# A change to a kernel

A Trainium2 kernel in raw Bass. Each change is traced through the code before it is run; then its result is given, and at the end why.

## The inputs

From the reference program:

~~~python
D_MODEL = 1024
BATCH = 1
SEQ = 256
DEPTH = 2
HEAD_DIM = 64
ROPE_THETA = 10000.0
A_HEADS = 8
A_CONFIGS = ((128, 1), (512, 4), (2048, 16))
B_HEADS = 8
B_KV_HEADS = 2
B_WINDOW = 128
C_HEADS = 8
IDX_HEADS = 8
IDX_DIM = 64
TOPK_MAX = 256
QUERY_BLOCK = 128
BAND_BLOCK = 128
D_FF = 2816
LN_EPS = 1e-5
DN_ALPHA = (2 * DEPTH) ** 0.25
DN_BETA = (8 * DEPTH) ** -0.25
A_W = A_HEADS * HEAD_DIM
B_QW = B_HEADS * HEAD_DIM
B_KW = B_KV_HEADS * HEAD_DIM
C_W = C_HEADS * HEAD_DIM
IN_SIZES = (A_W, A_W, A_W,
            B_QW, B_KW, B_KW,
            C_W, HEAD_DIM, HEAD_DIM,
            IDX_HEADS * IDX_DIM, IDX_DIM, IDX_HEADS,
            D_MODEL, D_MODEL, D_MODEL)
D_IN = sum(IN_SIZES)
D_ATTN = D_MODEL // 2
ATTN_HEADS = D_ATTN // HEAD_DIM
Q_BLOCK = 128
D_CONV = D_MODEL // 4
CONV_K = 3
D_POOL = D_MODEL // 4
POOL_WINDOWS = (2, 4, 8, 16)
POOL_GROUPS = len(POOL_WINDOWS)
POOL_GROUP_DIM = D_POOL // POOL_GROUPS
POOL_OUT_DIM = D_MODEL // POOL_GROUPS
def setup_inputs(seed=0):
    out = dict(first_inputs(seed))
    for name, value in second_inputs(seed + 1).items():
        if name != "x":
            out[name + "_2"] = value
    return out
def setup_inputs(seed=0):
    import zlib
    import numpy as np
    out = dict(_drawn_inputs(seed))
    spreads = {}
    factors = {'sink_b': 8.0, 'q_norm_g_2': 8.0, 'k_norm_g_2': 8.0, 'norm_ffn_g_2': 2.988}
    for name, (base, spread) in spreads.items():
        noise = np.random.default_rng([zlib.crc32(name.encode()), seed]).standard_normal(out[name].shape)
        drawn = base * np.exp(spread * noise) if base else spread * noise
        out[name] = __import__('jax').numpy.asarray(drawn.astype(out[name].dtype))
    for name, factor in factors.items():
        out[name] = (out[name] * factor).astype(out[name].dtype)
    return out
~~~

## The kernel

This version passes the check below. Parts that the changes do not touch are left out, as marked.

~~~python
from contextlib import ExitStack
import numpy as np
import concourse.bass as bass
from concourse import mybir
F32 = mybir.dt.float32
F32R = mybir.dt.float32r
I32 = mybir.dt.int32
ALU = mybir.AluOpType
ACT = mybir.ActivationFunctionType
AX = mybir.AxisListType.X
P = 128
SEQ, DM, LAYERS = 256, 1024, 2
TT = SEQ // P
# ... lines 14 to 16 left out
DFF = 2816
PANEL = 512
FJ = DFF // 256
# ... lines 20 to 32 left out
CHUNKS = {"ffn": 3 * FJ, "mix1": 36, "mix2": 30}
# ... lines 34 to 41 left out
def two_pi_parts():
    rest, parts = 2 * np.pi, []
    for _ in range(4):
        step = 2.0 ** (np.floor(np.log2(rest)) - 7)
        part = np.floor(rest / step) * step
# ... lines 47 to 68 left out
def build_program(nc, d, out):
    with ExitStack() as ctx:
        def sem(name):
            return ctx.enter_context(nc.semaphore(name))
        def sb(name, shape, dt=F32, scope=ctx):
            return scope.enter_context(nc.sbuf_tensor(name, shape, dt))
        def bank(name):
            return ctx.enter_context(nc.psum_tensor(name, [P, PANEL], F32))
        A = [bank("bankA0"), bank("bankA1")]
        O = [bank(f"bankO{i}") for i in range(4)]
        T = [bank("bankT0"), bank("bankT1")]
# ... lines 80 to 83 left out
        with ExitStack() as down:
            hT_hi = sb("hT_hi", [P, 2, SEQ], F32R, scope=down)
            hT_lo = sb("hT_lo", [P, 2, SEQ], F32R, scope=down)
            last_hi = sb("last_hi", [P, 2, SEQ], F32R, scope=down)
            last_lo = sb("last_lo", [P, 2, SEQ], F32R, scope=down)
# ... lines 89 to 112 left out
        oT_hi["A"] = sb("oT_hiA", [P, 4, SEQ], F32R)
        oT_lo["A"] = sb("oT_loA", [P, 4, SEQ], F32R)
# ... lines 115 to 201 left out
        h_ready = sem("h_ready")
        hT_psum = sem("hT_psum")
        hT_hi_done = sem("hT_hi_done")
# ... lines 205 to 309 left out
        def act_split(act, ph, g, i, n=CH, used=None):
            act.wait_ge(raw_loaded[i % RING], loaded(g, i))
            wait_slot(act, ph, i, used)
            act.activation(cut(W_HI[slot(ph, i)], n), cut(w_raw[:, i % RING, :], n), ACT.Copy).then_inc(hi_done, 1)
# ... lines 314 to 319 left out
        def act_part(act, i):
# ... lines 321 to 325 left out
            act.activation(W_HI[slot(0, h)][:, lo:hi], w_raw[:, h, lo:hi], ACT.Copy).then_inc(part_hi if i in EARLY_PARTS else hi_done, 1)
# ... lines 327 to 342 left out
        def pe_part(pe, at, dst, tok, k0, nk, first, last, hiT, loT, n=PANEL, col=0, pitch=PANEL):
# ... lines 344 to 352 left out
        def pe_transposes(pe, ph, tok, half):
# ... lines 354 to 357 left out
            for q in range(4):
                kt = 4 * half + q
                mm = pe.transpose(T[half][:, q * P:(q + 1) * P], buf[:, tok, kt * P:(kt + 1) * P], ident)
# ... lines 361 to 368 left out
        def pe_first_panel(pe, ph, g, banks, ready, n=PANEL):
            for tok in range(TT):
                for h in range(2):
                    by_part = ph == 0 and tok == 0
                    pe.wait_ge(xT_lo_done, ph * 4 + (2 * tok + h + 1))
                    if by_part and h == 0:
                        for t in range(2):
                            pe.wait_ge(part_lo, t + 1)
                            pe_part(pe, slot(ph, h), banks[tok], tok, t, 1, t == 0, False, xT_hi, xT_lo, n, col=t * PANEL)
                    else:
                        if by_part:
                            pe.wait_ge(part_lo, 3)
                        else:
                            pe.wait_ge(lo_done, chunk_no(g, h) + RING)
                        pe_part(pe, slot(ph, h), banks[tok], tok, 4 * h, 2, h == 0, False, xT_hi, xT_lo, n)
                    if tok == 0 and h == 1:
                        if ph == PH2:
                            keep_busy(pe, 12)
                        pe_transposes(pe, ph, 1, 0)
                    if by_part:
                        pe.wait_ge(lo_done, chunk_no(g, h) + RING)
                    mm = pe_part(pe, slot(ph, h), banks[tok], tok, 4 * h + 2, 2, False, h == 1, xT_hi, xT_lo, n, col=2 * PANEL)
                    if tok == 1:
                        mm.then_inc(chunk_used, 1)
                    elif h == 1:
                        mm.then_inc(ready, 1)
                if tok == 0:
                    pe_transposes(pe, ph, 1, 1)
        def act_xT(act, ph, tok, halves=(0, 1)):
            for half in halves:
                act.wait_ge(xT_psum, ph * 4 + (2 * tok + half + 1))
                act.activation(xT_hi[:, 4 * half:4 * half + 4, tok * P:(tok + 1) * P],
                               T[half].rearrange("p (k c) -> p k c", k=4), ACT.Copy).then_inc(xT_hi_done, 1)
        def dve_xT(dve, ph, tok, halves=(0, 1)):
            for half in halves:
                dve.wait_ge(xT_hi_done, ph * 4 + (2 * tok + half + 1))
                o = (slice(None), slice(4 * half, 4 * half + 4), slice(tok * P, (tok + 1) * P))
                dve.tensor_tensor(xT_lo[o], T[half].rearrange("p (k c) -> p k c", k=4),
                                  xT_hi[o].bitcast(F32), ALU.subtract).then_inc(xT_lo_done, 1)
        def sp_ffn(sp, ph, w_in, w_out, after_first=None):
            g = G[ph]
            def load_in(gg, i, k, h):
                v = w_raw[:, i % RING, :].rearrange("p (t s c) -> p t s c", t=4, s=2)
                sp_chunk(sp, gg, i, [(v[:, :, s, :], w_in[h, :, :, s, bass.ds(k * 256, 256)]) for s in range(2)])
            def load_out(gg, i, k):
                v = w_raw[:, i % RING, :].rearrange("p (t c) -> p t c", t=2)
                sp_chunk(sp, gg, i, [(v[:, t, :], w_out[bass.ds(k * 256 + t * P, P), :]) for t in range(2)])
            if after_first is None:
                load_in(g, 0, 0, 0)
                load_in(g, 1, 0, 1)
            else:
                after_first([w_raw[:, h, :].rearrange("p (t s c) -> p t s c", t=4, s=2) for h in range(2)],
                            [w_in[h, :, :, :, 0:256] for h in range(2)])
            load_in(g, 2, 1, 0)
            load_in(g, 3, 1, 1)
            load_out(g, 4, 0)
            if ph == 0:
                sp.dma_start(wide[:, P + HD:], d["c_wide"][:, P + HD:]).then_inc(masks_loaded, 16)
            if ph < PH2:
                sp_gain_bias(sp, ph, d["ln_g"][ph // 3, ph % 3, :], d["ln_b"][ph // 3, ph % 3, :])
            if ph < LAST and PHASES[ph + 1] == "mix2":
                sp.wait_ge(x_ready, ph * 4 + 4)
                sp.dma_start(mix_gain[:], d["norm_mix_g_2"][(ph + 1 - PH2) // 2].partition_broadcast(P)).then_inc(gain_loaded, 16)
            with sp.Fori(1, FJ - 1) as j:
                load_in(g + j, 2, j + 1, 0)
                load_in(g + j, 3, j + 1, 1)
                load_out(g + j, 4, j)
            load_out(g, 32, FJ - 1)
        H_STEPS = 2 * FJ
        HT_STEPS = FJ + 1
        def pe_ffn(pe, ph):
            g, f = G[ph], FFNS.index(ph)
            def down_half(i, tok, n, first, last, hi, lo):
                return pe_part(pe, slot(ph, i), O[2 * tok + n], tok, 0, 2, first, last, hi, lo, col=n * PANEL, pitch=DM)
            def down(i, tok, first, last, hi, lo):
                for n in range(2):
                    mm = down_half(i, tok, n, first, last, hi, lo)
                return mm
            def gate_up_half(gg, i, h):
                pe.wait_ge(lo_done, chunk_no(gg, i + h) + RING)
                for tok in range(TT):
                    mm = pe_part(pe, slot(ph, i + h), A[tok], tok, 4 * h, 4, h == 0, h == 1, xT_hi, xT_lo)
                    if h == 1 and tok == 0:
                        mm.then_inc(gu_ready, 1)
                mm.then_inc(chunk_used, 2 if i + h == 29 else 1)
            def gate_up(gg, i):
                for h in range(2):
                    gate_up_half(gg, i, h)
            def h_transposes(k, toks=range(TT)):
                for tok in toks:
                    pe.wait_ge(h_ready, f * H_STEPS + (2 * k + tok + 1))
                    for t in range(2):
                        mm = pe.transpose(T[0][:, (2 * t + tok) * P:(2 * t + tok + 1) * P],
                                          h_sb[:, tok * 256 + t * P:tok * 256 + (t + 1) * P], ident)
                mm.then_inc(hT_psum, 1)
            def hT_made(count):
                pe.wait_ge(hT_lo_done, f * HT_STEPS + count)
            pe_first_panel(pe, ph, g, O[0:2], gu_ready)
            gate_up_half(g, 2, 0)
            h_transposes(0)
            gate_up_half(g, 2, 1)
            hT_made(1)
            pe.wait_ge(lo_done, chunk_no(g, 4) + RING)
            for tok in range(TT):
                mm = down(4, tok, True, False, hT_hi, hT_lo)
            mm.then_inc(chunk_used, 1)
            with pe.Fori(1, FJ - 4) as j:
                h_transposes(j)
                gate_up(g + j, 2)
                hT_made(j + 1)
                pe.wait_ge(lo_done, chunk_no(g + j, 4) + RING)
                for tok in range(TT):
                    mm = down(4, tok, False, False, hT_hi, hT_lo)
                mm.then_inc(chunk_used, 1)
            h_transposes(FJ - 4)
            gate_up(g, 23)
            hT_made(FJ - 3)
            pe.wait_ge(lo_done, chunk_no(g, 25) + RING)
            for tok in range(TT):
                mm = down(25, tok, False, False, hT_hi, hT_lo)
            mm.then_inc(chunk_used, 1)
            h_transposes(FJ - 3)
            gate_up(g, 26)
            hT_made(FJ - 2)
            pe.wait_ge(lo_done, chunk_no(g, 28) + RING)
            down(28, 0, False, False, hT_hi, hT_lo)
            h_transposes(FJ - 2)
            gate_up(g, 29)
            hT_made(FJ - 1)
# ... lines 498 to 508 stand in the diff
            down_half(32, 1, 0, False, True, last_hi, last_lo).then_inc(acc_ready, 1)
            if ph + 1 != PH2:
                next_transposes(pe, ph, 0)
            down_half(32, 1, 1, False, True, last_hi, last_lo).then_inc(chunk_used, 1)
            if ph + 1 == PH2:
                next_transposes(pe, ph, 0)
            next_transposes(pe, ph, 1)
        def hT_cols(buf, tok):
            return buf.rearrange("p (k c) -> p k c", k=2)[:, :, tok * P:(tok + 1) * P]
        def act_ffn(act, ph, prefetch, before_last=None):
            g, f = G[ph], FFNS.index(ph)
            def tanh(k, banks, gg, i):
                for tok in range(TT):
                    if tok == 0:
                        act.wait_ge(gu_ready, f * FJ + (k + 1))
                    else:
                        act.wait_ge(chunk_used, chunk_no(gg, i) + RING)
                    if banks is A:
                        act.wait_ge(h_ready, f * H_STEPS + (2 * k + tok - 1))
                    act.activation(th_sb[:, tok * 256:(tok + 1) * 256], banks[tok][:, 0:256], ACT.Tanh,
                                   scale=0.5).then_inc(th_ready, 1)
            def hT(k, dst):
                act.wait_ge(hT_psum, f * HT_STEPS + (k + 1))
                act.activation(dst[:], T[0].rearrange("p (k c) -> p k c", k=2), ACT.Copy).then_inc(hT_hi_done, 1)
            def last_hT(tok):
                act.wait_ge(hT_psum, f * HT_STEPS + (FJ + tok))
                act.activation(last_hi[:, :, tok * P:(tok + 1) * P], hT_cols(T[0], tok), ACT.Copy).then_inc(hT_hi_done, 1)
            tanh(0, O, g, 1)
            act_split(act, ph, g, 4)
            hT(0, hT_hi)
            act_split(act, ph, g, 5)
            tanh(1, A, g, 3)
            act_split(act, ph, g, 6)
            hT(1, hT_hi)
            with act.Fori(1, FJ - 4) as j:
                act_split(act, ph, g + j, 4, used=chunk_no(g + j, 4))
                act_split(act, ph, g + j, 5, used=chunk_no(g + j, 5))
                tanh(j + 1, A, g + j, 3)
                act_split(act, ph, g + j, 6, used=chunk_no(g + j, 6))
                hT(j + 1, hT_hi)
            act_split(act, ph, g, 25)
            act_split(act, ph, g, 26)
            tanh(FJ - 3, A, g, 24)
            act_split(act, ph, g, 27)
            hT(FJ - 3, hT_hi)
            if before_last is not None:
                before_last()
            act_split(act, ph, g, 28)
            act_split(act, ph, g, 29)
            tanh(FJ - 2, A, g, 27)
            act_split(act, ph, g, 30)
            hT(FJ - 2, mid_hi)
            act_split(act, ph, g, 31)
            act_split(act, ph, g, 32)
            prefetch(0)
            tanh(FJ - 1, A, g, 30)
            last_hT(0)
            prefetch(1)
# ... lines 567 to 574 stand in the diff
                    dve.scalar_tensor_tensor(th_sb[:, c], th_sb[:, c], 1.0, banks[tok][:, 0:256], ALU.add,
                                             ALU.mult).then_inc(t1_done, 1)
                    dve.wait_ge(t1_done, n)
                    dve.scalar_tensor_tensor(h_sb[:, c], th_sb[:, c], h_scale, banks[tok][:, 256:512], ALU.mult,
                                             ALU.mult).then_inc(h_ready, 1)
            def hT(k, hi, lo):
                dve.wait_ge(hT_hi_done, f * HT_STEPS + (k + 1))
                dve.tensor_tensor(lo[:], T[0].rearrange("p (k c) -> p k c", k=2), hi[:].bitcast(F32),
                                  ALU.subtract).then_inc(hT_lo_done, 1)
            def last_hT(tok):
                dve.wait_ge(hT_hi_done, f * HT_STEPS + (FJ + tok))
                c = slice(tok * P, (tok + 1) * P)
                dve.tensor_tensor(last_lo[:, :, c], hT_cols(T[0], tok), last_hi[:, :, c].bitcast(F32),
                                  ALU.subtract).then_inc(hT_lo_done, 1)
            dve_split(dve, ph, g, 2)
            dve_split(dve, ph, g, 3)
            step(0, O)
            dve_split(dve, ph, g, 4)
            hT(0, hT_hi, hT_lo)
            dve_split(dve, ph, g, 5)
            step(1, A)
            dve_split(dve, ph, g, 6)
            hT(1, hT_hi, hT_lo)
            if angles is not None:
                angles[0](dve)
            with dve.Fori(1, FJ - 4) as j:
                dve_split(dve, ph, g + j, 4)
                dve_split(dve, ph, g + j, 5)
                step(j + 1, A)
                dve_split(dve, ph, g + j, 6)
                hT(j + 1, hT_hi, hT_lo)
            dve_split(dve, ph, g, 25)
            dve_split(dve, ph, g, 26)
            step(FJ - 3, A)
            if angles is not None:
                angles[1](dve)
            dve_split(dve, ph, g, 27)
            hT(FJ - 3, hT_hi, hT_lo)
            dve_split(dve, ph, g, 28)
            dve_split(dve, ph, g, 29)
            step(FJ - 2, A)
            dve_split(dve, ph, g, 30)
            hT(FJ - 2, mid_hi, mid_lo)
# ... lines 618 to 628 stand in the diff
            return FFN_BANKS if PHASES[ph] == "ffn" else MIX_BANKS
        def wait_bank(dve, ph, tok, n):
            ends = BASE[ph + 1] + RING
            if tok == 0:
                dve.wait_ge(acc_ready, ACC_BEFORE[ph] + n + 1)
            elif n == 1:
                dve.wait_ge(chunk_used, ends)
            elif PHASES[ph] == "ffn":
                dve.wait_ge(acc_ready, ACC_BEFORE[ph] + 3)
            else:
                dve.wait_ge(chunk_used, ends - 1)
        def ln_add(dve, ph, tok, n):
            wait_bank(dve, ph, tok, n)
            xs = x[:, tok, n * PANEL:(n + 1) * PANEL]
            dve.scalar_tensor_tensor(xs, xs, DN_ALPHA, banks_of(ph)[tok][n][:, :], ALU.mult,
                                     ALU.add).then_inc(ln_step[tok], 1)
        def ln_stats(dve, ph, tok, n):
            dve.wait_ge(ln_step[tok], ph * LN_STEPS + 2 * n + 1)
            dve.bn_stats(stats[:, tok, n, :], x[:, tok, n * PANEL:(n + 1) * PANEL]).then_inc(ln_step[tok], 1)
        def ln_sum(dve, ph, tok, n):
            ln_add(dve, ph, tok, n)
            ln_stats(dve, ph, tok, n)
        def ln_variance(dve, ph, tok):
            dve.wait_ge(ln_step[tok], ph * LN_STEPS + 4)
            dve.bn_aggr(mean_var[:, tok, :], stats[:, tok, :, :].rearrange("p a b -> p (a b)")).then_inc(ln_step[tok], 1)
            dve.wait_ge(ln_step[tok], ph * LN_STEPS + 5)
            dve.tensor_scalar(var_eps[:, tok, 0:1], mean_var[:, tok, 1:2], LN_EPS, None, ALU.add).then_inc(var_ready, 1)
        def ln_apply(dve, ph, tok, rstd_no):
            dve.wait_ge(gb_loaded, ph * 32 + 32)
            for n in range(2):
                c = slice(n * PANEL, (n + 1) * PANEL)
                dve.scalar_tensor_tensor(x[:, tok, c], x[:, tok, c], mean_var[:, tok, 0:1], gb[:, 0, c],
                                         ALU.subtract, ALU.mult).then_inc(ln_step[tok], 1)
                if n == 0:
                    dve.wait_ge(rstd_ready, rstd_no)
                dve.wait_ge(ln_step[tok], ph * LN_STEPS + 6 + n)
                dve.scalar_tensor_tensor(x[:, tok, c], x[:, tok, c], rstd[:, tok, 0:1], gb[:, 1, c],
                                         ALU.mult, ALU.add).then_inc(x_ready, 1)
        def pool_rstd(pool, no, tok):
            pool.wait_ge(var_ready, no)
            pool.tensor_tensor(rstd[:, tok, 0:1], var_eps[:, tok, 0:1], minus_half[:, 0:1], ALU.pow).then_inc(rstd_ready, 1)
        def sp_gain_bias(sp, ph, gain, bias):
            sp.wait_ge(x_ready, ph * 4 + 4)
            sp.dma_start(gb[:, 0, :], gain.partition_broadcast(P)).then_inc(gb_loaded, 16)
            sp.dma_start(gb[:, 1, :], bias.partition_broadcast(P)).then_inc(gb_loaded, 16)
        SMALL = [O[2], O[3], T[0], T[1]]
        ROPES = 6
        jobs1 = [("rope", 0, t) for t in range(TT)]
        jobs1 += [("rope", 1, t) for t in range(TT)]
        jobs1 += [("index", u) for u in range(6)]
        jobs1 += [("rope", 2, t) for t in range(TT)]
        jobs1 += [("rope", 3, t) for t in range(TT)]
        jobs1 += [("score", "B", u) for u in range(6)]
        jobs1 += [("rope", 4, t) for t in range(TT)]
        def value_jobs(n):
            return [("pT", n, 0), ("pT", n, 1), ("pT", n, 2), ("pT", n, 3), ("oT", n, 0), ("pT", n, 4), ("pT", n, 5),
                    ("oT", n, 1)]
        jobs1 += value_jobs("B")
        jobs1 += [("score", "C", u) for u in range(6)] + value_jobs("C")
        jobs1 += [("rope", 5, t) for t in range(TT)]
        jobs1 += [("score", "A", u) for u in range(6)] + value_jobs("A")
        jobs1 += [("mT", n, t) for n in range(2) for t in range(TT)]
        ORDER = "BCA"
        BRANCH_PANELS = [(13 + i, "BCA"[i % 3], i // 3) for i in range(6)]
        Q_OF = {"A": qa_T, "B": qb_T, "C": qc_T}
        UNITS = [(0, (0, 2, 4, 6)), (0, (1, 3, 5, 7)), (1, (0, 2)), (1, (1, 3)), (1, (4, 6)), (1, (5, 7))]
        def of_unit(ap, heads):
            return ap[:, heads[0]:heads[-1] + 1:2]
        def m_banks(i):
            return A if i % 2 == 0 else O[0:2]
        def panel_chunk(i):
            return 2 * i + 1 if i < 13 else 26 + i - 13
        M1 = Mixer("m1_", jobs1, ORDER, 19, panel_chunk, {(i, 0): i + 1 for i in range(19)})
        jobs2 = [("f",)] + [("qk", 0, t) for t in range(TT)] + [("qk", 1, t) for t in range(TT)] + [("c",), ("cT",)]
        jobs2 += [("score", "D", u) for u in range(6)] + value_jobs("D")
        jobs2 += [("mT", n, t) for n in range(2) for t in range(TT)]
        POOL_CHUNK, CONV_CHUNK, ATTN_CHUNK, WO_CHUNK = 18, 19, 24, 26
        def panel_chunk2(i):
            later = {9: POOL_CHUNK, 10: POOL_CHUNK, 11: CONV_CHUNK, 12: CONV_CHUNK, 13: 21, 14: 23,
                     15: ATTN_CHUNK, 16: ATTN_CHUNK + 1}
# ... lines 709 to 744 left out
        def pe_common(pe, M, ph, l, ml):
# ... lines 746 to 774 left out
            def values(n):
                for u, (tile, heads) in enumerate(UNITS):
# ... lines 777 to 781 left out
                    if u in (3, 5):
                        tile = u // 5
                        b, dst = take(("oT", n, tile))
                        for pair in range(HEADS // 2):
# ... lines 786 to 789 left out
                            for kk in range(tile + 1):
                                for parity in range(2):
                                    h = 2 * pair + parity
                                    v = {"A": va[:, kk, h * 64:h * 64 + 64], "D": va[:, kk, h * 64:h * 64 + 64],
# ... lines 794 to 850 left out
        def pe_mix1(pe, ph, l):
# ... lines 852 to 855 left out
            def rope_transposes(r, toks=range(TT)):
                for tok in toks:
# ... lines 858 to 862 left out
            def scores(kind, n, pairs):
                for first in pairs:
# ... lines 865 to 867 left out
                    for at in range(len(evens)):
                        for parity, (b, dst) in enumerate(pair):
# ... lines 870 to 872 left out
                            k = {None: kx_T[half, 3, 0:keys], "C": kx_T[half, 2, 0:keys],
                                 "B": kx_T[half, h // 4, 0:keys], "A": ka_T[half, h // 2, 0:keys]}[n]
# ... lines 875 to 878 left out
            pe_first_panel(pe, ph, g, A, M.panel_ready, MISC_W)
# ... lines 880 to 920 left out
            scores("score", "A", (0, 2))
            panel_part(10, 0, 0, 0, 2)
            scores("score", "A", (4,))
# ... lines 924 to 928 left out
            values("A")
# ... lines 930 to 940 left out
        def act_common(act, M, ph, l):
# ... lines 942 to 968 left out
            def p_transposed(n):
                for u, (tile, heads) in enumerate(UNITS):
                    b, src = ready(("pT", n, u))
                    c = u % 4 * PANEL
                    act.activation(pT[:, c:c + PANEL], src[:, :], ACT.Copy).then_inc(M.w_free[b], 1)
            def o_split(n):
                for tok in range(TT):
                    b, src = ready(("oT", n, tok))
                    act.activation(oT_hi[n][:, :, tok * P:(tok + 1) * P], src.rearrange("p (k c) -> p k c", k=4),
                                   ACT.Copy).then_inc(M.split_hi, 1)
# ... lines 979 to 984 left out
            def merged_hi(half):
                for tok in range(TT):
                    b, src = ready(("mT", half, tok))
                    act.activation(xT_hi[:, 4 * half:4 * half + 4, tok * P:(tok + 1) * P],
                                   src.rearrange("p (k c) -> p k c", k=4), ACT.Copy, scale=0.5).then_inc(M.split_hi, 1)
            return ready, panel_wait, splits, exps, p_transposed, o_split, gate, merged_hi
        def act_mix1(act, ph, l, prefetch):
# ... lines 992 to 994 left out
            def to_q_raw(r):
                for tok in range(TT):
# ... lines 997 to 999 left out
                    act.activation(q_raw[:, tok, :], m_banks(r)[tok][:, :], ACT.Copy).then_inc(M.m_free[r % 2][tok], 1)
            for tok in range(TT):
                panel_wait(0, tok)
                act.activation(misc[:, tok, :], A[tok][:, 0:MISC_W], ACT.Copy).then_inc(M.m_free[0][tok], 1)
# ... lines 1004 to 1023 left out
            for tok in range(TT):
                panel_wait(6, tok)
                act.activation(va[:, tok, :], A[tok][:, :], ACT.Copy).then_inc(M.m_free[0][tok], 1)
# ... lines 1027 to 1039 left out
            exps("A")
            splits(11)
            gate(10, 3)
            p_transposed("A")
            splits(12)
            gate(11, 4)
            o_split("A")
# ... lines 1047 to 1054 left out
            prefetch(0)
            merged_hi(1)
            prefetch(1)
# ... lines 1058 to 1108 left out
        def dve_common(dve, M, ph, l, ml):
# ... lines 1110 to 1147 left out
            def merge(i, gate, half, sums, toks=range(TT)):
                for tok in toks:
# ... lines 1150 to 1156 left out
            def merged_lo(half, toks=range(TT)):
                for tok in toks:
# ... lines 1159 to 1164 left out
        def dve_mix1(dve, ph, l, prefetch):
# ... lines 1166 to 1174 left out
            step = [0]
            def stepped(ins):
                step[0] += 1
                ins.then_inc(acc_step, 1)
            def stepped_wait():
                dve.wait_ge(acc_step, l * ACC_STEPS + step[0])
# ... lines 1181 to 1196 left out
            def stepped_before(back):
                dve.wait_ge(acc_step, l * ACC_STEPS + step[0] - back)
# ... lines 1199 to 1219 left out
            def logits(n, between={}):
# ... lines 1221 to 1223 left out
                for u, (tile, heads) in enumerate(UNITS):
# ... lines 1225 to 1228 left out
                    m = {"A": mask_a[:, SEQ - keys:SEQ], "B": mask_b[:, SEQ - keys:SEQ],
# ... lines 1230 to 1276 left out
            logits("A")
            normalise("A")
            splits(11)
            splits(12)
            o_split("A")
# ... lines 1282 to 1291 left out
            prefetch(0)
            merged_lo(1, (1,))
            prefetch(1)
# ... lines 1295 to 1356 left out
        def pe_mix2(pe, ph, l):
# ... lines 1358 to 1362 left out
            def qk_transposes(r, toks=range(TT)):
                for tok in toks:
# ... lines 1365 to 1449 left out
            pe_first_panel(pe, ph, g, A, M.panel_ready)
# ... lines 1451 to 1479 left out
        def act_mix2(act, ph, l, prefetch):
# ... lines 1481 to 1483 left out
            def staged(r):
                for tok in range(TT):
# ... lines 1486 to 1488 left out
                    act.activation(q_raw[:, tok, :], m_banks(r)[tok][:, :], ACT.Copy)
                    act.activation(S_sb[:, 2 * r + tok, :], m_banks(r)[tok][:, :], ACT.Square).then_inc(M.m_free[r % 2][tok], 1)
            act.wait_ge(small_loaded, l * (16 * (SMALL_LOADS)) + 16 * (SMALL_LOADS))
            act.activation(wf[:, :, 0:HEADS], wf_raw[:], ACT.Copy).then_inc(wf_hi_done, 1)
# ... lines 1493 to 1500 left out
            for tok in range(TT):
                panel_wait(2, tok)
                act.activation(va[:, tok, :], A[tok][:, :], ACT.Copy).then_inc(M.m_free[0][tok], 1)
            splits(4)
            for bank_no, dst in enumerate((cx_sb, cb_sb)):
                panel_wait(3, bank_no)
                act.activation(dst, m_banks(3)[bank_no].rearrange("p (c s) -> p c s", c=2), ACT.Copy).then_inc(M.m_free[1][bank_no], 1)
# ... lines 1508 to 1511 left out
            act.activation(u_pad[:, :, LAG:], A[1].rearrange("p (c s) -> p c s", c=2), ACT.Copy).then_inc(M.m_free[0][1], 1)
# ... lines 1513 to 1516 left out
            act.activation(conv_hi[:], tmp[:].rearrange("p (c s) -> p c s", c=2), ACT.Copy).then_inc(conv_hi_done, 1)
# ... lines 1518 to 1521 left out
            act.activation(pool_hi[:], window_d[:], ACT.Copy).then_inc(pool_hi_done, 1)
# ... lines 1523 to 1539 left out
            prefetch(0)
            prefetch(1)
# ... lines 1542 to 1598 left out
        def dve_mix2(dve, ph, l, prefetch):
# ... lines 1600 to 1611 left out
            def transposed(r, toks=range(TT)):
                for tok in toks:
# ... lines 1614 to 1656 left out
            def convolve():
# ... lines 1658 to 1661 left out
                dve.tensor_tensor(z_pad[:, :, 2:], A[0].rearrange("p (c s) -> p c s", c=2), cx_sb,
# ... lines 1663 to 1732 left out
            prefetch(0)
# ... lines 1734 to 1875 left out
        def _(act):
# ... lines 1877 to 1886 left out
            for ph, kind in enumerate(PHASES):
                def prefetch(h, ph=ph):
                    act_first_split(act, ph + 1, h)
                if kind == "ffn":
                    act_ffn(act, ph, prefetch, (lambda: act_tables(act)) if ph == 0 else None)
                else:
                    if kind == "mix1":
                        act_mix1(act, ph, ph // 3, prefetch)
                    else:
                        act_mix2(act, ph, (ph - PH2) // 2, prefetch)
# ... lines 1897 to 1899 left out
        def _(dve):
# ... lines 1901 to 1908 left out
            for ph, kind in enumerate(PHASES):
                def prefetch(h, ph=ph):
                    dve_first_split(dve, ph + 1, h)
                if kind == "ffn":
                    dve_ffn(dve, ph, 0.25 if ph < PH2 else 0.5, prefetch, (dve_angles, dve_angles_end) if ph == 0 else None)
                else:
                    if kind == "mix1":
                        dve_mix1(dve, ph, ph // 3, prefetch)
                    else:
                        dve_mix2(dve, ph, (ph - PH2) // 2, prefetch)
# ... lines 1919 to 1964 left out
~~~

## The check

Each version is built for the chip and then run in the instruction-level simulator with its race detector on. The run must end, and the outputs must be finite and agree with the reference within bounds. A version can fail by a data race, a semaphore race, a deadlock, NaN or inf, wrong values, a read of memory that it has not written, or a refusal by the build. The simulator fills memory that was never written with NaN and refuses most reads of bytes that still belong to an earlier tile.

## Change 1, to the kernel above

~~~diff
--- before.py
+++ after.py
@@ -498,11 +498,11 @@
             h_transposes(FJ - 1, (0,))
             pe.wait_ge(lo_done, chunk_no(g, 31) + RING)
             down(31, 0, False, False, mid_hi, mid_lo)
+            h_transposes(FJ - 1, (1,))
             hT_made(FJ)
             pe.wait_ge(lo_done, chunk_no(g, 32) + RING)
             for n in range(2):
                 down_half(32, 0, n, False, True, last_hi, last_lo).then_inc(acc_ready, 1)
-            h_transposes(FJ - 1, (1,))
             down(28, 1, False, False, hT_hi, hT_lo)
             down(31, 1, False, False, mid_hi, mid_lo).then_inc(chunk_used, 1)
             hT_made(FJ + 1)
@@ -567,8 +567,8 @@
             last_hT(1)
         def dve_ffn(dve, ph, h_scale, prefetch, angles=None):
             g, f = G[ph], FFNS.index(ph)
-            def step(k, banks, toks=range(TT)):
-                for tok in toks:
+            def step(k, banks):
+                for tok in range(TT):
                     n = f * H_STEPS + (2 * k + tok + 1)
                     c = slice(tok * 256, (tok + 1) * 256)
                     dve.wait_ge(th_ready, n)
@@ -618,11 +618,10 @@
             dve_split(dve, ph, g, 31)
             dve_split(dve, ph, g, 32)
             prefetch(0)
-            step(FJ - 1, A, (0,))
+            step(FJ - 1, A)
             last_hT(0)
-            step(FJ - 1, A, (1,))
+            prefetch(1)
             last_hT(1)
-            prefetch(1)
         FFN_BANKS, MIX_BANKS = [O[0:2], O[2:4]], [[O[0], A[0]], [O[1], A[1]]]
         LN_STEPS = 7
         def banks_of(ph):
~~~

### Trace

1. The diff, in order.
 - `pe_ffn`: `h_transposes(FJ - 1, (1,))` moves from after `hT_made(FJ)` and the two `down_half(32, 0, n, ...)` calls to before `hT_made(FJ)`. It touches bank `T[0]`, `h_sb`, `h_ready`, `hT_psum`.
 - `step` in `dve_ffn` loses `toks` and always runs both tokens (`th_sb`, `h_sb`, `A`).
 - DVE tail: both tokens' steps now come before `last_hT(0)`, and `prefetch(1)` comes before `last_hT(1)`.

2. Numbers. FJ = 11, H_STEPS = 22, HT_STEPS = 12. For f = 0, tok 0 of the last step makes `h_ready` 21 and tok 1 makes 22. The tok 0 transposes raise `hT_psum` to 11, the tok 1 ones to 12. `hT_made(11)` asks for tok 0's low half, `hT_made(12)` for tok 1's.

3. Does the moved wait deadlock? PE now needs `h_ready` 22 before `hT_made(11)`. DVE reaches 22 in `step(FJ - 1, A)`, which needs `th_ready` 21 and 22. ACT issues both tanh calls before `last_hT(0)`. Tok 1's tanh waits `chunk_used` for chunk 30, which `gate_up(g, 29)` gives before any of these PE lines. Then PE raises `hT_psum` to 11, ACT copies, DVE subtracts, and `hT_made(11)` is met. No cycle.

4. Does `prefetch(1)` before DVE's `last_hT(1)` block? PE's `hT_made(12)` now lies behind it. ACT already runs `last_hT(0)`, `prefetch(1)`, `last_hT(1)`, and DVE's `last_hT(1)` needs ACT's. So the slot and load that ACT's prefetch needs must arrive without tok 1's halves. The body of `dve_first_split` is left out; nothing printed makes its need later than ACT's.

5. Is `h_sb` overwritten early? Tok 1 of k = 10 writes columns 256:512. Their previous reader is `h_transposes(FJ - 2)`, complete before `hT_psum` 10, which ACT and then DVE's `hT(FJ - 2, mid_hi, mid_lo)` waited for. The new order keeps DVE behind that. The two tokens use disjoint `th_sb` and `h_sb` halves, and each step has its own `t1_done` wait. This closes.

6. Which columns of `T[0]` are used? The PE destination is `(2 * t + tok) * P`. Tok 0 writes 0:128 and 256:384; tok 1 writes 128:256 and 384:512. `T[0]` is [128, 512] fp32, exactly one 2 KiB bank. `hT_cols(T[0], 0)` reads 0:128 and 256:384. No bytes overlap, so tok 0's values stay; a transpose's clearing of written-bits does not alter data either.

7. Is the bank itself shared at one time? The readers of tok 0 are ACT's `act.activation(last_hi[:, :, tok * P:...], hT_cols(T[0], tok), ACT.Copy)`, after `hT_psum` 11, and DVE's `tensor_tensor(last_lo..., hT_cols(T[0], tok), ...)`, after the corresponding `hT_hi_done`. Earlier, `hT_made(11)` stood before tok 1's transposes, so both reads were finished first.

8. After the change PE runs: tok 0 transposes (`hT_psum` 11), `down(31, 0)`, wait `h_ready` 22, tok 1 transposes into `T[0]`. `h_ready` 22 comes from DVE's `step`, issued before DVE's `last_hT(0)`. It therefore says nothing about that DVE read. For ACT, `h_ready` 22 proves only that both tanh calls finished, and these precede its `last_hT(0)` copy. The wait for chunk 31's `lo_done` also precedes the copy: DVE splits chunk 31 before `step`. No wait on PE between the two transpose groups names an increment produced by either read.

9. Is there an opposite order, tok 1 write before tok 0 read? ACT waits only for `hT_psum` 11 and DVE for ACT's copy; neither asks for 12. So the PE write against the ACT read, and against the DVE read, is unordered in both directions. All 128 partitions are involved, hence every quadrant of the bank. The Trainium skill's PSUM page says two different engines on one bank and quadrant collide even at disjoint columns, and that semaphores must guard by bank, not by address.

10. The remaining places. Tok 1's own reads wait for `hT_psum` 12, and `hT_made(12)` stands before the later `next_transposes`. `last_hi` and `last_lo` use disjoint token columns. `A` is read by DVE's step before `last_hT(1)`, ahead of the next phase's use. These close.

11. Weighing. The unordered pair on bank `T[0]` occurs in every FFN phase and is not dependent on data. Values would likely come out right in simulation because columns are disjoint, so the only way through is a detector that looks at bytes alone. The forecast is a bank conflict between the tok 1 transposes and the tok 0 reads.

Verdict before the run: it fails with a data race (chance of passing: 14 in 100).

### Result

The version failed with a data race.

~~~text
PsumBankConflict: PSUM bank conflict (core 0): PE WRITE(bankT0) and the earlier Activation READ(bankT0) both use PSUM bank 6, partitions 0-31, and nothing orders them: the earlier instruction is Activation instruction #78 and engine PE is only synchronized with Activation instructions through #77.
Prior Instruction I-9594 : ACT Activation wait:S[hT_psum]>=11 out=[dt.float32r@last_hi_set:[[512, 128], [256, 2], [1, 128]]] in=[dt.float32@bankT0_set:[[512, 128], [256, 2], [1, 128]], 0, 1, 0] func=ActivationFunctionType.Copy  update:S[hT_hi_done]++1
Current Instruction I-1676 :  PE Matmult wait:S[h_ready]>=22 out=[dt.float32@bankT0_set+128:[[512, 128], [1, 128]]] in=[dt.float32@wide_set:[[1216, 128], [1, 128]], dt.float32@h_sb_set+256:[[512, 128], [1, 128]]] start_tensor_calc=True stop_tensor_calc=True is_transpose=True tile_size=(128, 128) tile_position=(0, 0) 
~~~

## Trying a fix

Step 8 found this fault: the message's PE Matmult, waiting `h_ready` 22, writes `bankT0` columns 128 onward, unordered against Activation #78's read after `hT_psum` 11. The repair restores `hT_made(FJ)` ahead of `h_transposes(FJ - 1, (1,))`, covering ACT's and DVE's token 0 reads.

~~~diff
--- before.py
+++ after.py
@@ -499,6 +499,6 @@
             pe.wait_ge(lo_done, chunk_no(g, 31) + RING)
             down(31, 0, False, False, mid_hi, mid_lo)
+            hT_made(FJ)
             h_transposes(FJ - 1, (1,))
-            hT_made(FJ)
             pe.wait_ge(lo_done, chunk_no(g, 32) + RING)
             for n in range(2):
~~~

DVE's `last_hT(0)` follows ACT's copy and alone raises `hT_lo_done` to 11, so PE's wait orders both reads before the token 1 transposes, and ACT's `last_hT(1)` after DVE's read. Those transposes still precede the `down_half(32, 0, n, ...)` calls. No counts change; DVE reaches 11 without token 1's transposes. The remaining risk is `prefetch(1)` before `last_hT(1)` on DVE, whose body is left out; ACT already uses that order, so a pass is likely. Chance of passing: 91 in 100.

The patched version passed the check.

The pass confirms that `hT_made(FJ)` ahead of the token 1 transposes removes the conflict, and that the kept DVE order runs through; the patched version was not run on a chip. The patch cures the fault with no more order than one shared bank needs. It gives up only placing those transposes before the wait for token 0's halves; they still precede the `down_half(32, 0, n, ...)` calls.

## Why change 1 failed

The rule is per bank and 32-partition quadrant, as the Trainium skill's PSUM page gives it: a PE write and another engine's read need an order even when their columns are disjoint. Before the change, `hT_made(FJ)` gave that order for ACT's read and DVE's.

A run of the failing version on a chip can go wrong: the PSUM page reports `PSUM_COLLISION` and mostly wrong data for the reader when such accesses overlap. Whether they overlap here is not run.

The trace in hindsight. The trace's forecast was right. Steps 7 and 8 decided it, and step 9 supplied the bank and quadrant rule. Step 10 closed tok 1's reads too early. In the failing version `hT_psum` 12 no longer follows DVE's tok 0 read of `T[0]`, so no printed line orders ACT's `last_hT(1)` read against that DVE read, and two engines' reads of one bank and quadrant need an order too. The message does not report this pair, the body of ACT's `prefetch(1)` between its two reads is left out, and the patch orders the pair. Step 4 rested on the left-out body of `dve_first_split`; the patched version keeps that DVE order and passes, which settles the deadlock doubt in the simulator. Step 11's doubt about "a detector that looks at bytes alone" is settled: the message compares banks and partitions. Its remark that values "would likely come out right in simulation" was a guess and was not run.

To carry over. When an access to a PSUM bank is moved ahead of a wait, check that every access to that bank and quadrant by another of PE, ACT and DVE is still ordered before it or after it, even when the columns are disjoint. A producer's count covers only what was issued before it, not the reads queued after it.
